# A change to a kernel

A Trainium2 kernel in raw Bass. Each change is traced through the code before it is run; then its result is given, and at the end why.

## The inputs

From the reference program:

~~~python
D_MODEL = 1024
BATCH = 1
SEQ = 256
DEPTH = 2
HEAD_DIM = 64
A_Q_HEADS = 8
A_KV_HEADS = 2
A_GROUP = A_Q_HEADS // A_KV_HEADS
WINDOW = 128
BLOCK = 128
ROPE_THETA = 500000.0
ROPE_DIM = HEAD_DIM // 4
A_WIDTH = A_Q_HEADS * HEAD_DIM
KV_WIDTH = A_KV_HEADS * HEAD_DIM
B_GROUPS = 8
B_GROUP_DIM = 64
B_WIDTH = B_GROUPS * B_GROUP_DIM
CHUNK = 128
EVEN_IN_WIDTH = A_WIDTH + 2 * KV_WIDTH + 2 * B_WIDTH
EVEN_MIX_WIDTH = A_WIDTH + B_WIDTH
POOL_WINDOWS = (2, 4, 8, 16)
POOL_GROUPS = len(POOL_WINDOWS)
POOL_WIDTH = D_MODEL
POOL_GROUP_DIM = POOL_WIDTH // POOL_GROUPS
MEM_LEN = 256
X_HEADS = 4
X_HEAD_DIM = D_MODEL // X_HEADS
N_EXPERTS = 16
N_EXPERT_GROUPS = 4
EXPERTS_PER_GROUP = N_EXPERTS // N_EXPERT_GROUPS
TOP_K = 2
D_EXPERT = D_MODEL // 2
ALPHA = (2.0 * DEPTH) ** 0.25
BETA = (8.0 * DEPTH) ** -0.25
LN_EPS = 1e-5
GRID_W = 64
CTX_LEN = 256
N_MIXERS = 3
Q_BLOCK = 128
ROPE_BASE = 10000.0
NORM_EPS = 1e-6
DIFF_DH = 64
DIFF_HEADS = D_MODEL // (2 * DIFF_DH)
def setup_inputs(seed=0):
    out = dict(first_inputs(seed))
    for name, value in second_inputs(seed + 1).items():
        if name != "x":
            out[name + "_2"] = value
    return out
def setup_inputs(seed=0):
    import zlib
    import numpy as np
    out = dict(_drawn_inputs(seed))
    spreads = {}
    factors = {'l0_sinks': 8.0,
     'l0_sgu_ln_b': 5.392,
     'ada_b_2': 3.25,
     'norm1_g_2': 8.0,
     'norm2_g_2': 6.848,
     'diff_q_norm_2': 8.0,
     'diff_k_norm_2': 8.0,
     'diff_lambda_q1_2': 64.0,
     'diff_lambda_k1_2': 64.0,
     'diff_lambda_q2_2': 8.0,
     'diff_lambda_k2_2': 8.0,
     'diff_subln_2': 8.0,
     'gqa_q_norm_2': 8.0,
     'gqa_k_norm_2': 8.0}
    for name, (base, spread) in spreads.items():
        noise = np.random.default_rng([zlib.crc32(name.encode()), seed]).standard_normal(out[name].shape)
        drawn = base * np.exp(spread * noise) if base else spread * noise
        out[name] = jnp.asarray(drawn.astype(out[name].dtype))
    for name, factor in factors.items():
        out[name] = (out[name] * factor).astype(out[name].dtype)
    return out
~~~

## The kernel

This version passes the check below. Parts that the changes do not touch are left out, as marked.

~~~python
from contextlib import ExitStack
import math
import numpy as np
import concourse.bass as bass
from concourse import mybir
F32 = mybir.dt.float32
F32R = mybir.dt.float32r
I32 = mybir.dt.int32
ACT = mybir.ActivationFunctionType
ALU = mybir.AluOpType
AXX = mybir.AxisListType.X
P = 128
TOK = 256
NT = TOK // P
D = 1024
KC = D // P
TILE = 2048
RAW, RING = 4, 4
# ... lines 19 to 25 left out
TWO_PI = 2.0 * math.pi
PI_HI, PI_MID = 6.28125, float(np.float32(0.0019350051879882812))
# ... lines 28 to 37 stand in the diff
PAIR_TILES = 12
MOE_TILES = PAIRS * PAIR_TILES
# ... lines 40 to 50 left out
MOD_COLS_AT = 16
# ... lines 52 to 64 left out
    def get(self, name):
        return self.n.get(name, 0)
    def add(self, name, k=1):
        self.n[name] = self.get(name) + k
    def at(self, name, offset=0):
# ... lines 70 to 84 left out
def build(nc, A, out):
    ctx = ExitStack()
    with ctx:
        def sb(name, shape, dt=F32):
            return ctx.enter_context(nc.sbuf_tensor(name, shape, dt))
        def sem(name):
            return ctx.enter_context(nc.semaphore(name))
        def dram(name, shape):
            return nc.dram_tensor(name, shape, F32, kind="Internal").ap()
        raw = sb("raw", [P, RAW, TILE])
        w_hi = sb("w_hi", [P, RING, TILE], F32R)
        w_lo = sb("w_lo", [P, RING, TILE], F32R)
# ... lines 97 to 101 left out
        H = sb("H", [P, NT, 2048])
        KT = sb("KT", [P, KC, 512])
        V = sb("V", [P, 4, D])
        QT = sb("QT", [P, KC, TOK])
        PB = sb("PB", [P, 4, 512])
        PT = sb("PT", [P, 2, 4, TOK])
        PRM = sb("PRM", [P, 2, D])
        TAB = sb("TAB", [P, 512])
        ident = sb("ident", [P, P])
# ... lines 111 to 114 left out
        bc = sb("bc", [P, B_COLS])
        rw = sb("rw", [P, KC, N_EXP])
        rw_hi = sb("rw_hi", [P, KC, N_EXP], F32R)
        rw_lo = sb("rw_lo", [P, KC, N_EXP], F32R)
# ... lines 119 to 124 stand in the diff
        trig = sb("trig", [P, 4, NT, 8])
        lam = sb("lam", [P, 4])
        bn = sb("bn", [P, 2, 6])
        mv = sb("mv", [P, 2])
        ms = sb("ms", [P, 6])
        st = sb("st", [P, 8, 4])
        hs = sb("hs", [P, 3, 32])
        rt = sb("rt", [P, 12, NT, N_EXP])
        route = sb("route", [1, 1], I32)
        PS = ctx.enter_context(nc.psum_tensor("PS", [P, 8, 512], F32))
# ... lines 135 to 137 left out
        raw_landed = [sem(f"raw_landed{i}") for i in range(RAW)]
        hi_done = sem("hi_done")
        lo_done = sem("lo_done")
        tile_used = sem("tile_used")
        wb_full, wb_freed = sem("wb_full"), sem("wb_freed")
        y_freed = sem("y_freed")
        o_full = sem("o_full")
        t_full, t_freed = sem("t_full"), sem("t_freed")
        src_ready = sem("src_ready")
        hi_evac = sem("hi_evac")
        aff_ready = sem("aff_ready")
        stat_ready = sem("stat_ready")
        stat_done = sem("stat_done")
        max_ready, exp_done, p_ready = sem("max_ready"), sem("exp_done"), sem("p_ready")
        silu_done, he_f32, he_hi_done, he_ready = sem("silu_done"), sem("he_f32"), sem("he_hi_done"), sem("he_ready")
        dve_step = sem("dve_step")
        act_step = sem("act_step")
        colin_landed, setup_landed, x_landed, tab_landed, prm_landed = \
            sem("colin_landed"), sem("setup_landed"), sem("x_landed"), sem("tab_landed"), sem("prm_landed")
        prm_used = sem("prm_used")
# ... lines 158 to 163 stand in the diff
        moe_landed = [sem(f"moe_landed{i}") for i in range(MOE_RING)]
        expert_sems = ["used",
# ... lines 166 to 171 left out
        gs = [{name: sem(f"l{layer}_{name}") for name in expert_sems} for layer in range(2)]
        result_ready = sem("result_ready")
        out_done = sem("out_done")
        PBf = PB[:, :, :].rearrange("p a b -> p (a b)")
        KTf = KT[:, :, :].rearrange("p a b -> p (a b)")
        Vf = V[:, :, :].rearrange("p a b -> p (a b)")
        PTf = PT[:, :, :, :].rearrange("p a b c -> p (a b c)")
        PRMf = PRM[:, :, :].rearrange("p a b -> p (a b)")
        rtf = rt[:, :, :, :].rearrange("p a b c -> p (a b c)")
        mod_sums = [KTf[:, layer * 512:(layer + 1) * 512] for layer in range(2)]
        mod_staged = [QT[0:96, 0, 0:P], rtf[0:96, 0:P]]
# ... lines 183 to 188 stand in the diff
        moe_extra = [Hf[:, 0:TILE], Hf[:, TILE:2 * TILE], Vf[:, 0:TILE], Vf[:, TILE:2 * TILE]]
        xe = [KTf[:, j * D:(j + 1) * D].rearrange("p (k s) -> p k s", s=P) for j in range(2)]
        hid_t = KTf[:, 2048:2560].rearrange("p (j s) -> p j s", s=P)
        onehot = PBf[:, 0:256].rearrange("p (t e s) -> p t e s", t=NT, e=2)
# ... lines 193 to 212 left out
        def rowb(ap):
            return ap.partition_broadcast(P)
        prm_loads = []
        for part in (2, 5):
# ... lines 217 to 227 left out
        diff_in, diff_out = A["diff_w_in_2"][0], A["diff_w_out_2"][0]
        gqa_in, gqa_out = A["gqa_w_in_2"][0], A["gqa_w_out_2"][0]
        loads = [(cond_in[0:32, :], A["c_2"].rearrange("a (i r) -> (a i) r", r=32)),
                 (cond_in[32:64, :], A["c_ctx_2"].rearrange("(i r) -> i r", r=32)),
                 (ident[:, :], A["c_ident"]),
                 (colin[C_N1:C_N1 + 16, :], A["norm1_g_2"].rearrange("l (k p) -> (l k) p", p=P)),
                 (colin[C_N2:C_N2 + 16, :], A["norm2_g_2"].rearrange("l (k p) -> (l k) p", p=P)),
                 (colin[C_POOL:C_POOL + 8, :], A["l1_pool_scale"].rearrange("(k p) -> k p", p=P)),
# ... lines 236 to 246 stand in the diff
                 (bc[:, B_LAM + 192:B_LAM + 256], rowb(A["diff_lambda_k2_2"][0])),
                 (bc[:, B_INVF:B_INVF + 8], rowb(A["c_invf"])),
# ... lines 249 to 254 stand in the diff
                loads.append((mod_sums[layer][rows, :], bias[layer, n]))
        assert len(loads) == N_COLIN + N_SETUP
        block = ctx.enter_context(nc.Block())
        @block.sync
        def _(sp):
            c = Count()
            def load(pieces):
                n = c.get("tile")
                slot = n % RAW
                if n >= RAW:
                    sp.wait_ge(lo_done, c.lo(n - RAW))
                else:
                    sp.wait_ge(ada_used, 2 * MOD_TILES - RAW + n + 1)
# ... lines 268 to 270 left out
                for dst, src in pieces(raw[:, slot, :]):
                    sp.dma_start(dst, src).then_inc(raw_landed[slot], 16)
# ... lines 273 to 280 left out
            def cols256(w, n0):
                def pieces(t):
                    v = t.rearrange("p (k n) -> p k n", n=256)
                    s = w[:, n0:n0 + 256].rearrange("(k p) n -> p k n", p=P)
                    return [(v[:, 4 * j:4 * j + 4, :], s[:, 4 * j:4 * j + 4, :]) for j in range(2)]
                load(pieces)
# ... lines 287 to 356 left out
            def gemm(w, n0, n1):
                for n in range(n0, n1, 512):
                    cols512(w, n)
            def by256(w, n0, n1):
                for n in range(n0, n1, 256):
                    cols256(w, n)
            def modulation(layer, first, last):
                rows = ada[layer].rearrange("(i r) (g w) -> i (r g) w", r=32, g=4)
                for i in range(first, last):
                    a = layer * MOD_TILES + i
                    if a >= RAW:
                        sp.wait_ge(ada_used, a - RAW + 1)
                    sp.dma_start(raw[:, a % RAW, 0:MOD_COLS], rows[i]).then_inc(ada_landed[a % RAW], 16)
            modulation(0, 0, RAW)
            for dst, src in loads[N_COLIN:]:
                sp.dma_start(dst, src, allow_slow_non_contiguous=True).then_inc(setup_landed, 16)
# ... lines 373 to 382 stand in the diff
                    cols256(A["l0_w_in"], 1536)
                else:
                    gemm(A["l1_w_in"], 0, D)
# ... lines 386 to 388 left out
                gemm(A[f"l{layer}_w_out"], 0, D)
                by256(A[f"l{layer}_xkv"], 0, D)
                gemm(A[f"l{layer}_xkv"], D, 2 * D)
# ... lines 392 to 401 stand in the diff
            sp.wait_ge(result_ready, 1)
            sp.dma_start(out[0].rearrange("(t p) d -> p t d", p=P), X[:, :, :]).then_inc(out_done, 16)
# ... lines 404 to 407 left out
        def _(pool):
            c = Count()
# ... lines 410 to 417 stand in the diff
                    lo()
# ... lines 419 to 428 left out
        def _(pe):
            c = Count()
            def tile_wait():
                pe.wait_ge(lo_done, c.lo(c.get("tile")))
                slot = c.get("tile") % RING
                return w_hi[:, slot, :], w_lo[:, slot, :]
            def tile_end(ins):
                ins.then_inc(tile_used, 1)
                c.add("tile")
            def wb_wait():
                if c.get("wb") >= 4:
                    pe.wait_ge(wb_freed, c.at("wb", -3))
                bank = PS[:, 4 + c.get("wb") % 4, :]
                c.add("wb")
                return bank
# ... lines 444 to 453 left out
            def at_wait():
                pe.wait_ge(wb_freed, c.at("wb"))
            def transpose_src(n=1):
                c.add("src", n)
                pe.wait_ge(src_ready, c.get("src"))
# ... lines 459 to 469 left out
            def gemm(groups, width=512):
                for _ in range(groups):
                    pair = y_wait()
                    tiles = width * KC // TILE
                    for h in range(tiles):
                        hi, lo = tile_wait()
                        nk = KC // tiles
                        for kk in range(nk):
                            k = h * nk + kk
                            for t in range(NT):
                                ins = parts(PS[:, 2 * pair + t, 0:width],
                                            at_hi[:, k, t * P:(t + 1) * P], at_lo[:, k, t * P:(t + 1) * P],
                                            hi[:, kk * width:(kk + 1) * width], lo[:, kk * width:(kk + 1) * width],
                                            k == 0, k == KC - 1)
                        tile_end(ins)
            def gemm_t(tiles):
                for _ in range(tiles):
                    bank = wb_wait()
                    hi, lo = tile_wait()
                    for m in range(2):
                        for k in range(KC):
                            at = k * 256 + m * P
# ... lines 492 to 497 stand in the diff
                    bank = wb_wait()
# ... lines 499 to 562 left out
            def o_bank():
                pair = y_wait()
                return PS[:, 2 * pair, :]
            def to_cols(srcs):
                for at in range(0, len(srcs), 4):
                    bank = wb_wait()
                    for j, s in enumerate(srcs[at:at + 4]):
                        ins = pe.transpose(bank[:, j * P:(j + 1) * P], s, ident[:, :])
                    ins.then_inc(wb_full, 1)
            pe.wait_ge(colin_landed, 16 * N_COLIN)
            bank = wb_wait()
            pe.transpose(bank[:, 0:C_ROWS], colin[0:C_ROWS, :], ident[0:C_ROWS, 0:C_ROWS]).then_inc(wb_full, 1)
            bank = wb_wait()
            pe.transpose(bank[0:32, 0:64], cond_in[:, :], ident[0:64, 0:64]).then_inc(wb_full, 1)
            pe.wait_ge(act_step, 1)
            pe.wait_ge(wb_freed, 1)
            bank = wb_wait()
            pe.matmul(bank[:, 0:64], select[0:32, 0:P], cond[:, :], start=True, stop=True).then_inc(wb_full, 1)
            pe.wait_ge(wb_freed, 3)
            def mod_cols(layer):
                pe.wait_ge(mod_in, 32 * (layer + 1))
                bank = wb_wait()
                pe.transpose(bank[:, 0:96], mod_staged[layer], ident[0:96, 0:96]).then_inc(wb_full, 1)
            def modulation(layer, first, last):
                for i in range(first, last):
                    a = layer * MOD_TILES + i
                    pe.wait_ge(ada_landed[a % RAW], 16 * (a // RAW + 1))
                    for n in range(3):
                        ins = pe.matmul(PS[32 * n:32 * n + 8, layer, :], spread_c[:, i, :], raw[:, a % RAW, n * 512:(n + 1) * 512],
# ... lines 592 to 599 stand in the diff
                to_at(H, wait=path)
                if not path:
# ... lines 602 to 611 stand in the diff
                    return pe.matmul(bank[:, 0:nk], QT[r, h, t * P:(t + 1) * P], KT[r, h, 0:nk], start=True, stop=True)
                state = {}
# ... lines 614 to 622 left out
                if path:
                    pe.wait_ge(kv_in, 32)
                attention(16, 2, scores, lambda i: nk // P, pv)
                to_at(H)
# ... lines 627 to 641 stand in the diff
                gemm(2)
                to_at(X)
                gemm_t(4)
                def scores(i, _, bank):
# ... lines 646 to 664 left out
            def moe(layer):
# ... lines 666 to 679 left out
                upto, ones = TAB[:, 256:384], TAB[:, 383:384].to_broadcast([P, P])
# ... lines 681 to 687 left out
                pair = y_wait(2)
# ... lines 689 to 693 left out
            def expert_tiles(layer, at):
                tiles = []
# ... lines 696 to 699 left out
            def experts_gathered(layer, pair):
# ... lines 701 to 723 left out
                def rows_of(p, at, bank):
                    for h in range(2):
                        tiles = expert_tiles(layer, at + 2 * h)
# ... lines 727 to 836 left out
            for layer in range(2):
# ... lines 838 to 878 left out
                else:
# ... lines 880 to 882 left out
                    for j2 in range(4):
                        bank = wb_wait()
# ... lines 885 to 888 left out
                        ins.then_inc(wb_full, 1)
                    at_wait()
                    hi, lo = tile_wait()
                    for g in range(4):
                        bank = wb_wait()
# ... lines 894 to 899 left out
                    at_wait()
                gemm(2)
                cross(layer)
# ... lines 903 to 912 stand in the diff
            state = {}
# ... lines 914 to 927 left out
            pe.wait_ge(y_freed, c.get("y"))
# ... lines 929 to 932 left out
        def _(act):
# ... lines 934 to 945 left out
            def ahead(more=RING):
                while c.get("split") < min(c.get("tile") + more, c.get("limit")):
                    split()
            def tiles(n):
                for _ in range(n):
                    c.add("tile")
                    ahead()
            def full():
                ahead()
                c.add("full")
                act.wait_ge(wb_full, c.get("full"))
            def bank():
                b = PS[:, 4 + c.get("wb") % 4, :]
                c.add("wb")
                return b
# ... lines 961 to 976 left out
            def root(ap):
                stat()
                nc.scalar.activation(ap, ap, ACT.Sqrt).then_inc(stat_done, 1)
            def hi_of(dst, src):
                nc.scalar.activation(dst, src, ACT.Copy).then_inc(hi_evac, 1)
            def to_at(affine=None):
                for t in range(NT):
                    for h in range(2):
                        dst = at_hi[:, 4 * h:4 * h + 4, t * P:(t + 1) * P]
                        if affine is not None and h:
# ... lines 987 to 989 left out
                            for k in range(4):
                                ins = nc.scalar.activation(tmp[:, k, :], b[:, k, :], ACT.Identity, scale=affA[:, 4 + k:5 + k],
                                                           bias=affine[:, 4 + k:5 + k])
# ... lines 993 to 1006 left out
            def plain(n):
                c.add("full", n)
                c.add("wb", n)
# ... lines 1010 to 1039 left out
            def attention(n, s_groups, nk, kind, scale, o_at=None, evac=None, chunks=None):
# ... lines 1041 to 1056 left out
                def copy_t(i):
# ... lines 1058 to 1062 left out
                    if kind in ("cross", "gqa"):
                        h, t = divmod(i, 2)
                        dst = PT[:, h % 2, 0:k, t * P:(t + 1) * P]
                    else:
                        dst = PT[:, i % 2, 0:k, 0:P]
# ... lines 1068 to 1079 left out
            def experts_gathered(layer):
                g = gs[layer]
                def outputs(p):
                    act.wait_ge(g["used"], down_at(p) + 4)
                    nc.scalar.activation(o_parts[0].rearrange("p (m n) -> p m n", m=2), PS[:, 6:8, :], ACT.Identity,
                                         scale=st[:, p % 2, 0:1]).then_inc(g["o_hi"], 1)
# ... lines 1086 to 1116 left out
            def shifts(cnd, layer, norm):
                first = cnd * 48 + 24 * norm
# ... lines 1119 to 1127 left out
            for dst, src in loads[:N_COLIN]:
                act.dma_start(dst, src, allow_slow_non_contiguous=True).then_inc(colin_landed, 16)
            c.add("full", 2)
            act.wait_ge(wb_full, 2)
# ... lines 1132 to 1143 left out
            act.wait_ge(setup_landed, 16 * N_SETUP)
            hi_of(rw_hi[:, :, :], rw[:, :, :])
            rms()
            stat()
# ... lines 1148 to 1156 stand in the diff
                    act.dma_start(KT[:, :, 0:TOK], kd_d).then_inc(kv_in, 16)
                    act.dma_start(V[:, 0:2, :], vd_d).then_inc(kv_in, 16)
                    act.dma_start(TAB[:, 0:256].rearrange("p (t c) -> p t c", t=NT),
                                  A["c_ax64"].rearrange("(t p) c -> p t c", p=P)).then_inc(tab_landed, 16)
                    rms()
                to_at(shifts(1 - path, 0, 0))
                if not path:
                    mod_to_dram(1)
                    c.n["limit"] = MOE_AT[0]
# ... lines 1166 to 1176 stand in the diff
                    act.wait_ge(stat_ready, c.get("stat"))
                    act.dma_start(kd_d, KT[:, :, 0:TOK]).then_inc(kv_out, 16)
                    act.dma_start(vd_d, V[:, 0:2, :]).then_inc(kv_out, 16)
# ... lines 1180 to 1194 left out
            plain(1)
            rms()
# ... lines 1197 to 1205 stand in the diff
            act.dma_start(kg_d, KT[:, 0:2, 0:TOK]).then_inc(kv_out, 16)
            act.dma_start(vg_d, V[:, 0:2, 0:TOK]).then_inc(kv_out, 16)
            act.wait_ge(kv_out, 32)
            act.dma_start(TAB[:, :], A["c_masks"]).then_inc(tab_landed, 16)
# ... lines 1210 to 1287 left out
            act.dma_start(KT[:, 0:2, 0:TOK], kg_d).then_inc(kv_in, 16)
            act.dma_start(V[:, 0:2, 0:TOK], vg_d).then_inc(kv_in, 16)
            act.dma_start(TAB[:, :].rearrange("p (t c) -> p t c", t=NT),
                          A["c_ax128"].rearrange("(t p) c -> p t c", p=P)).then_inc(tab_landed, 16)
            rms()
# ... lines 1293 to 1302 stand in the diff
            tiles(4)
            rms()
# ... lines 1305 to 1309 left out
        def _(dve):
            c = Count()
            def D1(ins):
                ins.then_inc(dve_step, 1)
                c.add("step")
                dve.wait_ge(dve_step, c.get("step"))
            def freed(ins):
                ins.then_inc(wb_freed, 1)
                dve.wait_ge(wb_freed, c.at("wb"))
            def y_done(ins):
                ins.then_inc(y_freed, 1)
                c.add("y")
                dve.wait_ge(y_freed, c.get("y"))
            def full():
                c.add("full")
                dve.wait_ge(wb_full, c.get("full"))
            def bank():
                b = PS[:, 4 + c.get("wb") % 4, :]
                c.add("wb")
                return b
# ... lines 1330 to 1341 left out
            def ready(ins):
                ins.then_inc(src_ready, 1)
                c.add("src")
                dve.wait_ge(src_ready, c.get("src"))
            def tiles(n):
                c.add("tile", n)
                dve.wait_ge(tile_used, c.get("tile"))
            def ybank(pair, t):
                return PS[:, 2 * (pair % 2) + t, :]
            def to_at(A8=None, B8=None):
# ... lines 1352 to 1354 left out
                def scale(j):
# ... lines 1356 to 1406 left out
            def residual_add(per_pair):
                for p in range(2):
                    pair = c.get("y")
# ... lines 1410 to 1421 left out
            def residual_gate(per_pair, to_rms=True):
                prm_wait()
                order = [(p, t) for p in range(2) for t in range(NT)] if per_pair else [(p, t) for t in range(NT) for p in range(2)]
                first, gated_by, last_of_pair = c.get("y"), {}, {p: max(j for j, o in enumerate(order) if o[0] == p) for p in range(2)}
# ... lines 1426 to 1463 left out
            def affine_of(cnd, layer, norm):
                first = cnd * 48 + (0 if norm == 0 else 24)
# ... lines 1466 to 1469 left out
            def y_to(dsts, width=512, per=2):
                pair = c.get("y")
                tiles(per)
                for t in range(NT):
                    ins = dve.tensor_copy(dsts[t], ybank(pair, t)[:, 0:width])
                    if t == NT - 1:
                        ins.then_inc(y_freed, 1)
                    else:
                        ins.then_inc(dve_step, 1)
                        c.add("step")
                c.add("y")
            def settled():
                dve.wait_ge(dve_step, c.get("step"))
                dve.wait_ge(stat_ready, c.get("ask"))
                dve.wait_ge(y_freed, c.get("y"))
            def head_norm(n, dh, at, gain, signal=False, first=0, nt=NT):
                v = H[:, first:first + nt, at:at + n * dh].rearrange("p t (h d) -> p t h d", h=n)
                sq = PBf[:, 0:nt * n * dh].rearrange("p (t h d) -> p t h d", t=nt, h=n)
                stats = [hs[:, j, 0:nt * n].rearrange("p (t h) -> p t h", t=nt) for j in range(3)]
                D1(dve.tensor_tensor(sq, v, v, ALU.mult))
                D1(dve.tensor_reduce(stats[0], sq, AXX, ALU.add))
                ask(dve.tensor_scalar(stats[1], stats[0], 1.0 / dh, RMS_EPS, ALU.mult, ALU.add))
                done()
                D1(dve.reciprocal(stats[2], stats[1]))
                D1(dve.tensor_tensor(v, v, stats[2].unsqueeze(3).to_broadcast([P, nt, n, dh]), ALU.mult))
# ... lines 1495 to 1514 stand in the diff
                n = dst.shape[1] if len(dst.shape) == 3 else 1
                freed(dve.tensor_copy(dst, b[:, 0:n * P].rearrange("p (k t) -> p k t", k=n)))
            def gated(n_f):
                def gu():
                    dve.wait_ge(tile_used, c.at("tile", 1))
# ... lines 1520 to 1545 left out
            def attention(n, s_groups, nk, kind, scale, o_at, o_evac):
# ... lines 1547 to 1567 left out
                def norm(i):
# ... lines 1569 to 1586 left out
                    else:
                        dve.reciprocal(s[:, 3:4], s[:, 1:2]).then_inc(wb_freed, 1)
                        c.add("wbn")
                        dve.wait_ge(wb_freed, c.get("wbn"))
# ... lines 1591 to 1605 left out
            for small in (hs[:, :, :], mv[:, :], lam[:, :]):
                D1(dve.memset(small, 0.0))
            D1(dve.memset(ms[:, 4:5], RMS_EPS))
            dve.wait_ge(colin_landed, 16 * N_COLIN)
# ... lines 1610 to 1615 stand in the diff
            full()
            bank()
            full()
            rep_c = bank()[:, 0:64].rearrange("p (c i) -> p i c", c=2).unsqueeze(3).to_broadcast([P, MOD_TILES, 2, 4])
            own_g = select[:, P:P + 4].unsqueeze(1).unsqueeze(1).to_broadcast([P, MOD_TILES, 2, 4])
            dve.tensor_tensor(spread_c[:, :, :].rearrange("p i (c g) -> p i c g", c=2), rep_c, own_g, ALU.mult)\
                .then_inc(wb_freed, 2)
            dve.wait_ge(wb_freed, 3)
            dve.wait_ge(setup_landed, 16 * N_SETUP)
            def mod_cols(layer):
                full()
                freed(dve.tensor_copy(modcol[:, layer, :], bank()[:, 0:96]))
                dve.wait_ge(wb_freed, c.get("wb"))
            def lambda_column():
# ... lines 1630 to 1637 left out
                D1(dve.tensor_scalar(bc[:, B_SUB:B_SUB + 128], bc[:, B_SUB:B_SUB + 128], 1.0 - LAMBDA_INIT, None, ALU.mult))
            def mod_sum(layer):
                dve.wait_ge(ada_used, MOD_TILES * (layer + 1))
                for n in range(3):
# ... lines 1642 to 1647 stand in the diff
            hi_wait()
# ... lines 1649 to 1654 stand in the diff
                if path:
                    rms_to_h()
                to_at(a, b8)
                if path:
# ... lines 1659 to 1681 stand in the diff
                    c.add("o")
                    dve.wait_ge(o_full, c.get("o"))
                    t, h = divmod(i, 8)
                    y_done(dve.tensor_copy(H[:, t, (h // 4) * 512:(h // 4 + 1) * 512], ybank(c.get("y"), 0)))
                attention(16, 2, lambda i: nk, "diff", 64 ** -0.5, lambda i: i % 4 == 3, o_evac)
                dve.wait_ge(y_freed, c.get("y"))
# ... lines 1688 to 1696 left out
            diff(0)
            mod_cols(1)
# ... lines 1699 to 1720 stand in the diff
                for _ in range(NT):
                    ready(dve.tensor_copy(hs[:, 0, 0:1], hs[:, 0, 0:1]))
# ... lines 1723 to 1793 left out
            def experts_gathered(layer):
                g = gs[layer]
                def made(p):
                    shape = [P, NT, 2, SLOTS]
# ... lines 1798 to 1968 left out
            a, b8 = affine_of(0, 1, 0)
# ... lines 1970 to 1998 stand in the diff
            attention(16, 1, lambda i: 512, "gqa", 128 ** -0.5, lambda i: i % 4 == 3, o_evac)
# ... lines 2000 to 2005 left out
            dve.tensor_copy(hs[:, 0, 0:1], hs[:, 0, 0:1]).then_inc(result_ready, 1)
# ... lines 2007 to 2017 left out
def constants():
# ... lines 2019 to 2021 left out
    own = np.where(i[None, :] <= i[:, None], 0.0, -1e30)
# ... lines 2023 to 2033 left out
    row, cl = np.arange(TOK) // 64, np.arange(TOK) % 64
    for dh in (64, 128):
        half = dh // 2
# ... lines 2037 to 2054 left out
~~~

## The check

Each version is built for the chip and then run in the instruction-level simulator with its race detector on. The run must end, and the outputs must be finite and agree with the reference within bounds. A version can fail by a data race, a semaphore race, a deadlock, NaN or inf, wrong values, a read of memory that it has not written, or a refusal by the build. The simulator fills memory that was never written with NaN and refuses most reads of bytes that still belong to an earlier tile.

## Change 1, to the kernel above

~~~diff
--- before.py
+++ after.py
@@ -28,10 +28,10 @@
 PI_LO = TWO_PI - PI_HI - PI_MID
 ROUND = 12582912.0
 C_N1, C_N2, C_POOL, C_SGUB, C_ROWS = 0, 16, 32, 40, 48
-B_SINK, B_RBIAS, B_DQ, B_DK, B_SUB, B_GQ, B_GK, B_LAM, B_INVF, B_BEFORE, B_COLS = \
-    0, 8, 24, 88, 152, 280, 408, 536, 792, 800, 816
+B_SINK, B_RBIAS, B_SUB, B_LAM, B_INVF, B_BEFORE, B_COLS = 0, 8, 24, 152, 408, 416, 432
+G_DQ, G_DK, G_GQ, G_GK, G_COLS = 0, 1, 2, 3, 4
 N_COLIN = 7
-N_SETUP = 27
+N_SETUP = 29
 SLOTS = 64
 T_IOTA = 384
 PAIRS = N_EXP // 2
@@ -119,6 +119,10 @@
         cond_in = sb("cond_in", [64, 32])
         cond = sb("cond", [32, 64])
         select = sb("select", [P, P + 4])
+        gain_in = sb("gain_in", [G_COLS, P])
+        gains = sb("gains", [P, 2, G_COLS])
+        swap = [sb(f"swap{dh}", [P, P]) for dh in (64, 128)]
+        ones = [sb(f"ones{dh}", [P, P]) for dh in (64, 128)]
         spread_c = sb("spread_c", [P, MOD_TILES, 8])
         pos_i = sb("pos_i", [P, NT], I32)
         pos_f = sb("pos_f", [P, NT])
@@ -158,6 +162,7 @@
         ada_landed = [sem(f"ada_landed{i}") for i in range(RAW)]
         ada_used = sem("ada_used")
         mod_ready = sem("mod_ready")
+        head_copied, head_summed, head_root = sem("head_copied"), sem("head_summed"), sem("head_root")
         mod_out, mod_in = sem("mod_out"), sem("mod_in")
         kv_out, kv_in = sem("kv_out"), sem("kv_in")
         route_ready = sem("route_ready")
@@ -183,6 +188,12 @@
         QTf = QT[:, :, :].rearrange("p a b -> p (a b)")
         sgu_raw = KTf[:, 2048:3072].rearrange("p (g s) -> p g s", g=8)
         WT = QTf[:, 1024:2048].rearrange("p (g t) -> p g t", g=8)
+        head_squares = [PB[:, j, :] for j in range(2)]
+        head_rows = [PB[:, 2 + j, :] for j in range(2)]
+        head_rstd = [PTf[:, j * 512:(j + 1) * 512] for j in range(2)]
+        head_terms = [PTf[:, (2 + j) * 512:(3 + j) * 512] for j in range(2)]
+        def head_bank(j, what):
+            return PS[:, 2 * (j % 2) + what, :]
         silu_buf = PBf[:, 0:512].rearrange("p (s t) -> p s t", s=2)
         he_buf = PBf[:, 512:1024].rearrange("p (s t) -> p s t", s=2)
         Hf = H[:, :, :].rearrange("p a b -> p (a b)")
@@ -236,11 +247,7 @@
                  (colin[C_SGUB:C_SGUB + 8, :], A["l0_sgu_b"]),
                  (bc[:, B_SINK:B_SINK + 8], rowb(A["l0_sinks"])),
                  (bc[:, B_RBIAS:B_RBIAS + 16], rowb(A["router_bias"])),
-                 (bc[:, B_DQ:B_DQ + 64], rowb(A["diff_q_norm_2"][0])),
-                 (bc[:, B_DK:B_DK + 64], rowb(A["diff_k_norm_2"][0])),
                  (bc[:, B_SUB:B_SUB + 128], rowb(A["diff_subln_2"][0])),
-                 (bc[:, B_GQ:B_GQ + 128], rowb(A["gqa_q_norm_2"][0])),
-                 (bc[:, B_GK:B_GK + 128], rowb(A["gqa_k_norm_2"][0])),
                  (bc[:, B_LAM:B_LAM + 64], rowb(A["diff_lambda_q1_2"][0])),
                  (bc[:, B_LAM + 64:B_LAM + 128], rowb(A["diff_lambda_k1_2"][0])),
                  (bc[:, B_LAM + 128:B_LAM + 192], rowb(A["diff_lambda_q2_2"][0])),
@@ -249,6 +256,11 @@
                  (bc[:, B_BEFORE:B_BEFORE + 16], rowb(A["c_before"])),
                  (rw[:, :, :], A["router_w"].rearrange("(k p) n -> p k n", p=P)),
                  (pos_i[:, :], A["positions"][0].rearrange("(t p) -> p t", p=P))]
+        for row, gain in ((G_DQ, A["diff_q_norm_2"]), (G_DK, A["diff_k_norm_2"])):
+            for half in range(2):
+                loads.append((gain_in[row:row + 1, 64 * half:64 * half + 64], gain[0:1, :]))
+        for row, gain in ((G_GQ, A["gqa_q_norm_2"]), (G_GK, A["gqa_k_norm_2"])):
+            loads.append((gain_in[row:row + 1, :], gain[0:1, :]))
         bias = A["ada_b_2"].rearrange("l (g n w) -> l n g w", g=4, n=3)
         for layer in range(2):
             for _, n, rows in mod_parts:
@@ -373,10 +385,13 @@
             sp.dma_start(X[:, :, :], A["ctx_2"][0].rearrange("(t p) d -> p t d", p=P)).then_inc(x_landed, 16)
             modulation(0, RAW, MOD_TILES)
             modulation(1, 0, MOD_TILES)
-            gemm(diff_in, 0, 3 * D)
+            gemm(diff_in, 2 * D, 3 * D)
+            by256(diff_in, D, 2 * D)
+            by256(diff_in, 0, D)
             gemm(diff_out, 0, D)
             ffn(0)
-            gemm(gqa_in, D, D + 512)
+            cols256(gqa_in, D + 256)
+            cols256(gqa_in, D)
             for layer in range(2):
                 if layer == 0:
                     gemm(A["l0_w_in"], 0, 1536)
@@ -392,10 +407,14 @@
                 by256(A[f"l{layer}_xq"], 0, D)
                 gemm(A[f"l{layer}_xo"], 0, D)
                 moe(layer)
-            gemm(diff_in, 0, 3 * D)
+            gemm(diff_in, 2 * D, 3 * D)
+            by256(diff_in, D, 2 * D)
+            by256(diff_in, 0, D)
             gemm(diff_out, 0, D)
             ffn(0)
-            gemm(gqa_in, 0, D + 512)
+            cols256(gqa_in, D + 256)
+            cols256(gqa_in, D)
+            by256(gqa_in, 0, D)
             gemm(gqa_out, 0, D)
             ffn(1)
             assert c.get("tile") == TOTAL
@@ -410,8 +429,11 @@
             def lo():
                 n = c.get("tile")
                 pool.wait_ge(hi_done, c.at("tile", 1))
-                nc.gpsimd.tensor_tensor(w_lo[:, n % RING, :], raw[:, n % RAW, :],
-                                        w_hi[:, n % RING, :].bitcast(F32), ALU.subtract).then_inc(lo_done, 1)
+                for q in range(4):
+                    part = slice(q * 512, (q + 1) * 512)
+                    ins = nc.gpsimd.tensor_tensor(w_lo[:, n % RING, part], raw[:, n % RAW, part],
+                                                  w_hi[:, n % RING, part].bitcast(F32), ALU.subtract)
+                ins.then_inc(lo_done, 1)
                 c.add("tile")
             def lo_until(end, head=0):
                 for _ in range(head):
@@ -492,6 +514,31 @@
                             ins = parts(bank[:, m * TOK:(m + 1) * TOK], hi[:, at:at + P], lo[:, at:at + P],
                                         at_hi[:, k, :], at_lo[:, k, :], k == 0, k == KC - 1)
                     tile_end(ins)
+            def heads_t(tiles, wide, turned):
+                freed = c.get("wb")
+                pe.wait_ge(y_freed, c.get("y"))
+                def sums(j):
+                    c.add("head")
+                    pe.wait_ge(head_copied, c.get("head"))
+                    if j >= 2:
+                        pe.wait_ge(wb_freed, freed + j - 1)
+                    ins = pe.matmul(head_bank(j, 0), ones[wide][:, :], head_squares[j % 2], start=True, stop=True)
+                    if turned:
+                        ins = pe.matmul(head_bank(j, 1), swap[wide][:, :], head_rows[j % 2], start=True, stop=True)
+                    ins.then_inc(head_summed, 1)
+                for j in range(tiles):
+                    gemm_t(1)
+                    if j:
+                        sums(j - 1)
+                sums(tiles - 1)
+            def tables(wide):
+                transpose_src()
+                bank = wb_wait()
+                for j in range(4):
+                    src = TAB[:, j % 2 * 256 + j // 2 * P:j % 2 * 256 + j // 2 * P + P] if wide else PB[:, 0, j * P:(j + 1) * P]
+                    ins = pe.transpose(bank[:, j * P:(j + 1) * P], src, ident[:, :])
+                ins.then_inc(wb_full, 1)
+                at_wait()
             def gated(n_f):
                 pair = y_wait(2)
                 def gu():
@@ -592,8 +639,19 @@
                                         start=i == 0, stop=i == MOD_TILES - 1)
                     ins.then_inc(ada_used, 1)
             modulation(0, 0, MOD_TILES)
-            modulation(1, 0, MOD_COLS_AT)
+            modulation(1, 0, MOD_COLS_AT - 8)
+            pe.wait_ge(setup_landed, 16 * N_SETUP)
+            bank = wb_wait()
+            pe.transpose(bank[:, 0:G_COLS], gain_in[:, :], ident[0:G_COLS, 0:G_COLS]).then_inc(wb_full, 1)
+            gains_at = c.get("wb")
+            modulation(1, MOD_COLS_AT - 8, MOD_COLS_AT)
             mod_cols(0)
+            pe.wait_ge(wb_freed, gains_at)
+            bank = wb_wait()
+            for wide in range(2):
+                ins = pe.matmul(bank[:, 2 * wide:2 * wide + 2], swap[wide][:, :], gains[:, 0, 2 * wide:2 * wide + 2],
+                                start=True, stop=True)
+            ins.then_inc(wb_full, 1)
             modulation(1, MOD_COLS_AT, MOD_SOURCE_AT)
             def diff(path):
                 nk = TOK * (1 + path)
@@ -602,10 +660,10 @@
                     modulation(1, MOD_SOURCE_AT, MOD_TILES)
                     at_wait()
                     pe.wait_ge(mod_ready, 6)
-                gemm(6)
-                for t in range(NT):
-                    transpose_src()
-                    to_cols([H[:, t, j * P:(j + 1) * P] for j in range(16)])
+                gemm(2)
+                if path:
+                    tables(0)
+                heads_t(8, 0, path)
                 def scores(i, m, bank):
                     t, h = divmod(i, 8)
                     r = slice(64 * m, 64 * m + 64)
@@ -627,15 +685,12 @@
                 gemm(2)
                 to_at(H)
                 gated(F_FFN // P)
-            def gqa_kv_cols(t, first):
-                return [H[:, t, first + j * P:first + (j + 1) * P] for j in range(2)]
             diff(0)
             mod_cols(1)
             to_at(H)
-            gemm(1)
-            for t in range(NT):
-                transpose_src()
-                to_cols(gqa_kv_cols(t, 0))
+            gemm(1, 256)
+            heads_t(1, 1, False)
+            at_wait()
             def cross(layer):
                 to_at(H)
                 gemm_t(4)
@@ -903,10 +958,9 @@
                 moe(layer)
             diff(1)
             to_at(H)
-            gemm(3)
-            for t in range(NT):
-                transpose_src()
-                to_cols([H[:, t, j * P:(j + 1) * P] for j in range(10)])
+            gemm(1, 256)
+            tables(1)
+            heads_t(5, 1, True)
             def scores(i, _, bank):
                 h, t = divmod(i, 2)
                 return pe.matmul(bank, QT[:, h, t * P:(t + 1) * P], KT[:, h // 4, :], start=True, stop=True)
@@ -1148,9 +1202,31 @@
             nc.scalar.activation(lam[:, 0:2], lam[:, 0:2], ACT.Exp).then_inc(stat_done, 1)
             mod_to_dram(0)
             mod_from_dram(0)
-            plain(1)
-            def heads(n):
-                root(hs[:, 1, 0:NT * n])
+            plain(3)
+            def heads_t(n, wide, turned):
+                freed, first = c.get("wb"), c.get("head")
+                def rooted(j):
+                    act.wait_ge(head_summed, first + j + 1)
+                    if j >= 2:
+                        act.wait_ge(wb_freed, freed + j - 1)
+                    nc.scalar.activation(head_rstd[j % 2], head_bank(j, 0), ACT.Sqrt, scale=1.0 / (64, P)[wide],
+                                         bias=ms[:, 4:5]).then_inc(head_root, 1)
+                ahead()
+                for j in range(n):
+                    c.add("tile")
+                    act.wait_ge(tile_used, c.get("tile"))
+                    if j >= 2:
+                        act.wait_ge(head_summed, first + j - 1)
+                    b = bank()
+                    ins = nc.scalar.activation(head_squares[j % 2], b, ACT.Square)
+                    if turned:
+                        ins = nc.scalar.activation(head_rows[j % 2], b, ACT.Copy)
+                    ins.then_inc(head_copied, 1)
+                    if j:
+                        rooted(j - 1)
+                    ahead()
+                rooted(n - 1)
+                c.add("head", n)
             def diff(path):
                 nk = TOK * (1 + path)
                 if path:
@@ -1166,11 +1242,10 @@
                     ahead()
                     mod_from_dram(1)
                 prm()
-                for _ in range(4):
-                    tiles(2)
-                    heads(8)
                 tiles(4)
-                plain(8)
+                if path:
+                    plain(1)
+                heads_t(8, 0, path)
                 if not path:
                     ahead()
                     c.add("stat")
@@ -1197,9 +1272,8 @@
             to_at(shifts(1, 1, 0))
             act.dma_start(X[:, :, :], A["x"][0].rearrange("(t p) d -> p t d", p=P)).then_inc(x_landed, 16)
             c.add("y", 1)
-            tiles(2)
-            heads(2)
-            plain(NT)
+            tiles(1)
+            heads_t(1, 1, False)
             ahead()
             c.add("stat")
             act.wait_ge(stat_ready, c.get("stat"))
@@ -1293,10 +1367,9 @@
             to_at(shifts(0, 1, 0))
             c.add("y", 3)
             prm()
-            for n in range(3):
-                tiles(2)
-                heads((4, 4, 2)[n])
-            plain(3 * NT)
+            tiles(1)
+            plain(1)
+            heads_t(5, 1, True)
             attention(16, 1, lambda i: 512, "gqa", 128 ** -0.5, o_at=lambda i: i % 4 == 3, chunks=lambda i: 4,
                       evac=lambda i: (at_hi[:, 2 * (i // 4):2 * (i // 4) + 2, :], o_bank().rearrange("p (k q) -> p k q", k=2)))
             c.add("y", 2)
@@ -1495,20 +1568,40 @@
                 for t in range(nt):
                     g = bc[:, gain:gain + dh].unsqueeze(1).to_broadcast([P, n, dh])
                     (ready if signal else D1)(dve.tensor_tensor(v[:, t, :, :], v[:, t, :, :], g, ALU.mult))
-            def axial(n, dh, at, signal=False):
-                q = dh // 4
-                for t in range(NT):
-                    tab = TAB[:, 0:NT * 2 * dh].rearrange("p (t c) -> p t c", t=NT)[:, t, :]
-                    v = H[:, t, at:at + n * dh].rearrange("p (h d) -> p h d", h=n)
-                    v4 = H[:, t, at:at + n * dh].rearrange("p (h a b q) -> p h a b q", h=n, a=2, b=2)
-                    r4 = PBf[:, 0:n * dh].rearrange("p (h a b q) -> p h a b q", h=n, a=2, b=2)
-                    s4 = tab[:, dh:2 * dh].rearrange("p (a b q) -> p a b q", a=2, b=2)
-                    for b in range(2):
-                        D1(dve.tensor_tensor(r4[:, :, :, b, :], v4[:, :, :, 1 - b, :],
-                                             s4[:, :, b, :].unsqueeze(1).to_broadcast([P, n, 2, q]), ALU.mult))
-                    D1(dve.tensor_tensor(v, v, tab[:, 0:dh].unsqueeze(1).to_broadcast([P, n, dh]), ALU.mult))
-                    (ready if signal else D1)(dve.tensor_tensor(v, v, PBf[:, 0:n * dh].rearrange("p (h d) -> p h d", h=n),
-                                                                ALU.add))
+            def heads_t(dsts, gain, turned):
+                first = c.get("head")
+                for j, dst in enumerate(dsts):
+                    dve.wait_ge(head_root, first + j + 1)
+                    b = bank()
+                    at = (first - c.get("head_first") + j) % 2
+                    D1(dve.reciprocal(head_rstd[at], head_rstd[at]))
+                    rstd = head_rstd[at].rearrange("p (b t) -> p b t", b=2)
+                    if turned:
+                        shape = [P, 2, TOK]
+                        for part, src in ((0, b), (1, head_bank(at, 1))):
+                            D1(dve.scalar_tensor_tensor(head_terms[part].rearrange("p (b t) -> p b t", b=2),
+                                                        src.rearrange("p (b t) -> p b t", b=2), gains[:, part, gain:gain + 1],
+                                                        TAB[:, part * TOK:(part + 1) * TOK].unsqueeze(1).to_broadcast(shape),
+                                                        ALU.mult, ALU.mult))
+                        D1(dve.tensor_tensor(head_terms[0], head_terms[0], head_terms[1], ALU.add))
+                        dve.tensor_tensor(dst, head_terms[0].rearrange("p (b t) -> p b t", b=2), rstd, ALU.mult)\
+                            .then_inc(wb_freed, 1)
+                    else:
+                        dve.scalar_tensor_tensor(dst, b.rearrange("p (b t) -> p b t", b=2), gains[:, 0, gain:gain + 1], rstd,
+                                                 ALU.mult, ALU.mult).then_inc(wb_freed, 1)
+                c.add("head", len(dsts))
+                dve.wait_ge(wb_freed, c.get("wb"))
+            def tables(wide):
+                if wide:
+                    ready(dve.tensor_copy(hs[:, 0, 0:1], hs[:, 0, 0:1]))
+                else:
+                    for cs in range(2):
+                        src = TAB[:, 0:256].rearrange("p (t c d) -> p t c d", t=NT, c=2)[:, :, cs, :]
+                        (ready if cs else D1)(dve.tensor_copy(PB[:, 0, cs * 256:(cs + 1) * 256].rearrange("p (t m d) -> p t m d", t=NT, m=2),
+                                                              src.unsqueeze(2).to_broadcast([P, NT, 2, 64])))
+                full()
+                freed(dve.tensor_copy(TAB[:, :], bank()))
+                dve.wait_ge(wb_freed, c.get("wb"))
             def cols_out(dst):
                 full()
                 b = bank()
@@ -1610,6 +1703,16 @@
             D1(dve.tensor_copy(select[0:32, 0:P].rearrange("p (r g) -> p r g", g=4),
                                ident[0:32, 0:32].unsqueeze(2).to_broadcast([32, 32, 4])))
             D1(dve.tensor_reduce(select[:, P:P + 4], ident[:, :].rearrange("p (r g) -> p g r", g=4), AXX, ALU.add))
+            for wide in range(2):
+                quarter = (16, 32)[wide]
+                dst = swap[wide][:, :].rearrange("p (a b q) -> p a b q", b=2, q=quarter)
+                src = ident[:, :].rearrange("p (a b q) -> p a b q", b=2, q=quarter)
+                for b in range(2):
+                    D1(dve.tensor_copy(dst[:, :, b, :], src[:, :, 1 - b, :]))
+                D1(dve.memset(ones[wide][:, :], float(wide)))
+            for half in range(2):
+                own = slice(64 * half, 64 * half + 64)
+                D1(dve.memset(ones[0][own, own], 1.0))
             full()
             dve.wait_ge(act_step, 1)
             freed(dve.tensor_copy(col[:, :], bank()[:, 0:C_ROWS]))
@@ -1642,6 +1745,8 @@
                     rows = slice(32 * n, 32 * n + 8)
                     dve.tensor_tensor(mod_sums[layer][rows, :], mod_sums[layer][rows, :], PS[rows, layer, :], ALU.add)\
                         .then_inc(mod_ready, 1)
+            full()
+            freed(dve.tensor_copy(gains[:, 0, :], bank()[:, 0:G_COLS]))
             dve.wait_ge(x_landed, 16)
             rms_to_h()
             lambda_column()
@@ -1649,6 +1754,9 @@
             D1(lo_of(rw_lo[:, :, :], rw[:, :, :], rw_hi[:, :, :]))
             mod_sum(0)
             mod_cols(0)
+            full()
+            freed(dve.tensor_copy(gains[:, 1, :], bank()[:, 0:G_COLS]))
+            dve.wait_ge(wb_freed, c.get("wb"))
             def diff(path):
                 nk = TOK * (1 + path)
                 a, b8 = affine_of(1 - path, 0, 0)
@@ -1659,23 +1767,14 @@
                     dve.wait_ge(tab_landed, 16 * 7)
                 else:
                     mod_sum(1)
-                for n in range(4):
-                    y_to([H[:, t, n * 512:(n + 1) * 512] for t in range(NT)])
-                    settled()
-                    head_norm(8, 64, n * 512, (B_DQ, B_DK)[n // 2], signal=n == 3 and not path)
-                    if path:
-                        axial(8, 64, n * 512, signal=n == 3)
                 for n in range(2):
                     y_to([V[:, 2 * path + u, n * 512:(n + 1) * 512] for u in range(NT)])
                 settled()
-                for t in range(NT):
-                    for j in range(4):
-                        if j < 2:
-                            cols_out(QT[:, 4 * j:4 * j + 4, t * P:(t + 1) * P])
-                        else:
-                            k0 = path * TOK + t * P
-                            cols_out(KT[:, 4 * j - 8:4 * j - 4, k0:k0 + P])
-                dve.wait_ge(wb_freed, c.get("wb"))
+                if path:
+                    tables(0)
+                c.n["head_first"] = c.get("head")
+                heads_t([KT[:, 2 * j:2 * j + 2, path * TOK:(path + 1) * TOK] for j in range(4)], G_DK, path)
+                heads_t([QT[:, 2 * j:2 * j + 2, :] for j in range(4)], G_DQ, path)
                 if not path:
                     ask(dve.tensor_copy(hs[:, 0, 0:1], hs[:, 0, 0:1]))
                 def o_evac(i):
@@ -1699,22 +1798,10 @@
             a, b8 = affine_of(1, 1, 0)
             rms_to_h(asked=True)
             to_at(a, b8)
-            y_to_split = c.get("y")
-            tiles(2)
-            for t in range(NT):
-                D1(dve.tensor_copy(H[:, t, 0:256], ybank(y_to_split, t)[:, 0:256]))
-                ins = dve.tensor_copy(V[:, t, 0:256], ybank(y_to_split, t)[:, 256:512])
-                if t == NT - 1:
-                    ins.then_inc(y_freed, 1)
-                else:
-                    D1(ins)
-            c.add("y")
+            y_to([V[:, t, 0:256] for t in range(NT)], 256, 1)
             settled()
-            head_norm(2, P, 0, B_GK, signal=True)
-            for t in range(NT):
-                cols_out(KT[:, 0:2, t * P:(t + 1) * P])
-            dve.wait_ge(wb_freed, c.get("wb"))
-            dve.wait_ge(y_freed, c.get("y"))
+            c.n["head_first"] = c.get("head")
+            heads_t([KT[:, 0:2, 0:TOK]], G_GK, False)
             ask(dve.tensor_copy(hs[:, 0, 0:1], hs[:, 0, 0:1]))
             def cross(layer):
                 dve.wait_ge(x_landed, 16 * (3 + layer))
@@ -1970,29 +2057,12 @@
             rms_to_h(asked=True)
             to_at(a, b8)
             dve.wait_ge(tab_landed, 16 * 8)
-            for n in range(2):
-                y_to([H[:, t, n * 512:(n + 1) * 512] for t in range(NT)])
-                settled()
-                head_norm(4, P, n * 512, B_GQ)
-                axial(4, P, n * 512)
-            pair = c.get("y")
-            tiles(2)
-            for t in range(NT):
-                D1(dve.tensor_copy(H[:, t, D:D + 256], ybank(pair, t)[:, 0:256]))
-                ins = dve.tensor_copy(V[:, 2 + t, 0:256], ybank(pair, t)[:, 256:512])
-                if t == NT - 1:
-                    ins.then_inc(y_freed, 1)
-                else:
-                    D1(ins)
-            c.add("y")
+            y_to([V[:, 2 + t, 0:256] for t in range(NT)], 256, 1)
             settled()
-            head_norm(2, P, D, B_GK)
-            axial(2, P, D, signal=True)
-            for t in range(NT):
-                for j in range(2):
-                    cols_out(QT[:, 4 * j:4 * j + 4, t * P:(t + 1) * P])
-                cols_out(KT[:, 0:2, TOK + t * P:TOK + (t + 1) * P])
-            dve.wait_ge(wb_freed, c.get("wb"))
+            tables(1)
+            c.n["head_first"] = c.get("head")
+            heads_t([KT[:, 0:2, TOK:2 * TOK]], G_GK, True)
+            heads_t([QT[:, 2 * j:2 * j + 2, :] for j in range(4)], G_GQ, True)
             def o_evac(i):
                 j = i // 4
                 o_split(at_hi[:, 2 * j:2 * j + 2, :], at_lo[:, 2 * j:2 * j + 2, :], 2)
~~~

### Trace

1. The diff, in order.
 - Constants: `bc` goes from 816 to 432 columns, `G_*` is new, and N_SETUP goes from 27 to 29.
 - SBUF: `gain_in`, `gains`, two `swap`, two `ones`. Semaphores: `head_copied`, `head_summed`, `head_root`.
 - Views: squares and rows in PB, rstd and terms in PT, `head_bank` in PSUM banks 0-3.
 - Loads: four gain broadcasts leave and six rows of `gain_in` arrive.
 - sp: the weight tile order changes. Pool: `lo` becomes four pieces.
 - PE: `heads_t`, `tables`, the gain transpose and gain swap; `gemm(6)`, `gemm(1)` and `gemm(3)` shrink.
 - ACT: `heads_t`, `plain` counts. DVE: `heads_t`, `tables`, swap and ones construction, gain evacuations, removal of `axial`, and new call sites.

2. Loads and space. 27 - 4 + 6 = 29, so the assert on `len(loads)` holds. Rows 0 and 1 of `gain_in` are written in two halves and rows 2 and 3 whole, so all [4, 128] are written; PE waits for `setup_landed` before reading it. Bytes per partition: 512 + 32 + 1024 + 1024 added, 384 * 4 = 1536 removed, a net growth of 1056, which is small. Closed.

3. Weight order. diff: 4 tiles for V, then 4 for K, then 4 for Q, against 12 before. gqa: 2 against 2, and 1 + 1 + 4 = 6 against 6. `TOTAL` is kept. `gemm(1, 256)` gives `tiles` = 1 and nk = 8 with stride 256, which is the `cols256` layout. `gemm_t` reads `k * 256 + m * P`, the same layout. Closed.

4. Pool pieces. Only the last piece increments `lo_done`. The Trainium skill page on TensorE calls GPSIMD strict FIFO per Q7 core, and the GPSIMD page says an instruction completes when all eight cores have. Each core has therefore finished its earlier quarters. Closed.

5. Gains. PE banks are numbered wb 0, 1, 2 at the start, 3 for the gain transpose, 4 for `mod_cols(0)` and 5 for the gain swap. DVE takes them in the same order, and ACT moves from `plain(1)` to `plain(3)`. The swap matmul waits for `wb_freed` >= 4, after `gains[:, 0, :]` is written. `swap` is built by DVE before its first `full()`. The column map (a, b, q) to (a, 1-b, q) equals the old `axial` exchange, and the gains are exchanged with the values. Closed.

6. Tables. For wide=1 the sources j = 0..3 are cos t0, cos t1, sin t0, sin t1; for wide=0 PB holds the same order with each 64 columns doubled. `src_ready` has one signal and one wait per call. ACT overwrites PB[:, 0] only after `tile_used` of a later PE tile, and PE's `at_wait` lies between. Closed.

7. The heads ring, with 8 tiles. At j=0 ACT waits for `tile_used`, writes squares 0 and increments `head_copied`. PE runs `gemm_t` for tile 1, then `sums(0)`. ACT takes tile 1, then `rooted(0)`, and DVE takes tile 0. At j=4 `sums(4)` needs `wb_freed` >= freed + 3, which means tile 2 is finished; banks 0 and 1 and rstd 0 are free by then. ACT's second write of squares 0, at j=2, waits for `head_summed` >= first + 1. At j=7 `gemm_t` needs the bank of tile 3, which depends on no later tile. There is no cycle. Should ACT's own `wb` count lag, `head_summed` already carries the same PE wait. DVE's read of the swap bank follows `head_root`, which follows `head_summed`. Operands are legal: one PSUM tensor and SBUF others. Closed.

8. ACT keeps `c.add("y", 3)` in the last block though PE now makes one y group. Is it a count used in a wait? The printed lines show no ACT wait on `y_freed`, and ACT's `o_bank` is left out. If only the pair parity matters, 3 and 1 agree. Left open, not needed.

9. Tile counts per engine. PE counts in `tile_end`; ACT's `heads_t` has `c.add("tile")`. DVE waits through `c.add("tile", n)` and `dve.wait_ge(tile_used, c.get("tile"))`. Does DVE's `heads_t` count its tiles? Its body calls `bank()`, waits for `head_root`, and ends with `c.add("head", len(dsts))` and a `wb_freed` wait. Nothing adds "tile". Before the change the six `y_to` calls of diff counted 12 tiles; now two calls count 4, while PE still raises `tile_used` by 12. `Count.add` touches only the named key. DVE is 8 behind after `diff(0)`'s projections.

10. Consequence with numbers. Let F be the FFN's tiles. Before the gqa V product, PE has raised `tile_used` to 12 + 4 + F = 16 + F. DVE, counting the output projection and FFN as before, holds 4 + 4 + F = 8 + F. Then `y_to([V[:, t, 0:256] ...], 256, 1)` calls `tiles(1)` and waits for `tile_used` >= 9 + F, already met. Next comes `dve.tensor_copy(dsts[t], ybank(pair, t)[:, 0:width])`. Does another wait cover it? `to_at` just before is DVE's own production of the operand; PE's `gemm(1, 256)` consumes it afterwards. `y_to` has no other wait, and `settled()` waits only for DVE's own `y_freed`, `dve_step` and `stat_ready`. Nothing orders the copy after the matmuls into the same bank.

11. Could an unseen line restore the count? Lines 1688-1696 are left out, but they are unchanged, and before the change no correction of 8 was due there. The same shortage already reaches the output projection in `diff(0)` and `gated`, whose wait is `c.at("tile", 1)`: both come earlier than step 10. `residual_gate`'s own wait is left out. After the gqa K tile the shortage becomes 9.

12. Weighing. The layouts, ring, gains and tables hold. The missing tile count on DVE makes its `tile_used` waits pass early on every schedule, so DVE reads PSUM banks with nothing ordering it after TensorE's writes. The Trainium skill's PSUM page says such same-bank access is not arbitrated, and colliding reads return wrong data. Stale values would follow, but the race detector should meet the unordered access first. The forecast is a data race on the y banks, in or just after `diff(0)`.

Verdict before the run: it fails with a data race (chance of passing: 6 in 100).

### Result

The version failed with a data race.

~~~text
PsumBankConflict: PSUM bank conflict (core 0): DVE READ(PS) and the earlier PE WRITE(PS) both use PSUM bank 0, partitions 0-31, and nothing orders them: the earlier instruction is PE instruction #823 and engine DVE is only synchronized with PE instructions through #815.
Prior Instruction I-2965 :  PE Matmult out=[dt.float32@PS_set:[[4096, 128], [1, 512]]] in=[dt.float32r@w_lo_set+512:[[8192, 128], [1, 512]], dt.float32r@at_hi_set+256:[[2048, 128], [1, 128]]] start_tensor_calc=False stop_tensor_calc=False tile_size=(128, 128) tile_position=(0, 0) 
Current Instruction I-16261 : DVE TensorTensor wait:S[tile_used]>=6 out=[dt.float32@PB_set:[[2048, 128], [1, 512]]] in=[dt.float32@PS_set:[[4096, 128], [1, 512]], dt.float32@PRM_set:[[2048, 128], [1, 512]]] op=AluOpType.mult  update:S[dve_step]++1
~~~

## Trying a fix

Step 9 found this fault. The message's `tile_used`>=6 is its 4 counted V tiles plus 2 for the first `diff_out` pair; 12 + 2 = 14 is due. PE #823 writes bank 0, while DVE is ordered only through #815. DVE's `heads_t` must count `len(dsts)` tiles.

~~~diff
--- before.py
+++ after.py
@@ -1591,4 +1591,5 @@
                                                  ALU.mult, ALU.mult).then_inc(wb_freed, 1)
                 c.add("head", len(dsts))
+                c.add("tile", len(dsts))
                 dve.wait_ge(wb_freed, c.get("wb"))
             def tables(wide):
~~~

The added count gives 4 + 4 + 4 = 12 after the projections of each `diff`, 1 + 1 after the first gqa block and 1 + 5 after the last, which are PE's own totals, so later `tile_used` waits regain their old meaning. All DVE calls pass through this one function. No wait can exceed what PE raises. The remaining risk is a second fault in the unseen attention waits, or ACT's `c.add("y", 3)`, where parity likely decides. Chance of passing: 82 in 100.

The patched version passed the check.

The run confirms that the one added count closes the race; the patched version was not run on a chip. It cures the fault: DVE's `tile_used` waits again ask for what PE has raised. It adds no order beyond what the kernel had before the change, and gives up no part of the change. ACT's `c.add("y", 3)` was left as it stood, and this run passes with it.

## Why change 1 failed

The rule that decides the case is that a running count used in a semaphore wait must advance with every increment that the wait is meant to cover. It comes from the code's counting. Before the change the six `y_to` calls of `diff` kept DVE's count, each through `tiles(per)`, and gqa's K and V pair called `tiles(2)` directly.

A run on a chip can go wrong too: the Trainium skill's PSUM page says such collisions are not arbitrated and colliding reads return wrong data.

The trace in hindsight. Step 9 decided it, and step 11 named the output projection of `diff(0)`, where the message falls; step 10's worked example in gqa is a later victim of the same cause. Step 1 is false where it says "six rows of `gain_in` arrive"; there are six loads into four rows, as step 2 counts them. Step 7's remark that the bank of tile 3 "depends on no later tile" is too wide: PE runs `sums(3)` after `gemm_t` for tile 4, and ACT runs `rooted(3)` after it has copied tile 4. Its finding of no cycle is not affected. Step 11 left open the wait of `residual_gate`, whose lines are left out; the message prints a DVE wait that is likely that one. The fix section's split of the 6 into 4 and 2 rests on those left-out lines as well. Step 8's doubt about `c.add("y", 3)` stands unchanged in the patched version, so it trips nothing in the simulator; its effect on a chip is not run.

To carry over. When a consumer loop is replaced by one synchronized through a new semaphore, check that each engine still advances every running count that its later waits use, such as `tile` against `tile_used` here.
